# A change to a kernel

A Trainium2 kernel in Tile. Each change is traced through the code before it is run; then its result is given, and at the end why.

## The inputs

From the reference program:

~~~python
D_MODEL = 1024
BATCH = 1
SEQ = 512
DEPTH = 1
N_MIXERS = 4
CHUNK = 64
CONV_K = 5
PLE_DIM = 256
GDN_QK_HEADS = 8
GDN_V_HEADS = 16
GDN_HEAD_DIM = 128
GDN_KEY_WIDTH = GDN_QK_HEADS * GDN_HEAD_DIM
GDN_VAL_WIDTH = GDN_V_HEADS * GDN_HEAD_DIM
GDN_CONV_CH = 2 * GDN_KEY_WIDTH + GDN_VAL_WIDTH
GDN_IN = GDN_CONV_CH + GDN_VAL_WIDTH + 4 * GDN_V_HEADS
M2_D_INNER = 2 * D_MODEL
M2_HEAD_DIM = 64
M2_HEADS = M2_D_INNER // M2_HEAD_DIM
M2_GROUPS = 4
M2_HEADS_PER_GROUP = M2_HEADS // M2_GROUPS
M2_STATE = 128
M2_CONV_CH = M2_D_INNER + 2 * M2_GROUPS * M2_STATE
M2_IN = M2_D_INNER + M2_CONV_CH + 2 * M2_HEADS
HG_EXPAND = 128
HG_HEADS = D_MODEL // HG_EXPAND
HG_WIDTH = HG_HEADS * HG_EXPAND
HG_IN = 5 * HG_WIDTH
GLA_HEADS = 4
GLA_KEY_WIDTH = D_MODEL // 2
GLA_VAL_WIDTH = D_MODEL
GLA_K = GLA_KEY_WIDTH // GLA_HEADS
GLA_V = GLA_VAL_WIDTH // GLA_HEADS
GLA_GATE_RANK = 16
GLA_GATE_TEMP = 16.0
GLA_IN = 2 * GLA_KEY_WIDTH + 2 * GLA_VAL_WIDTH + 2 * GLA_GATE_RANK
~~~

The reference program's inputs, by name, type and shape:

~~~text
x: float32 [1, 512, 1024]
p: float32 [1, 1, 512, 256]
gdn_w_in: float32 [1, 1024, 6208]
gdn_conv_w: float32 [1, 5, 4096]
gdn_a_log: float32 [1, 2, 16]
gdn_dt_bias: float32 [1, 2, 16]
gdn_norm_w: float32 [1, 128]
gdn_w_out: float32 [1, 2048, 1024]
m2_w_in: float32 [0, 1024, 5184]
m2_conv_w: float32 [0, 5, 3072]
m2_conv_b: float32 [0, 3072]
m2_a_log: float32 [0, 2, 32]
m2_dt_bias: float32 [0, 2, 32]
m2_d: float32 [0, 32]
m2_norm_w: float32 [0, 2048]
m2_w_out: float32 [0, 2048, 1024]
hg_w_in: float32 [0, 1024, 5120]
hg_lb_logits: float32 [1, 1024]
hg_norm_w: float32 [0, 128]
hg_w_out: float32 [0, 1024, 1024]
gla_w_in: float32 [0, 1024, 3104]
gla_w_gk: float32 [0, 2, 16, 512]
gla_b_gk: float32 [0, 2, 512]
gla_norm_w: float32 [0, 256]
gla_w_out: float32 [0, 1024, 1024]
ln_g: float32 [1, 2, 1024]
ln_b: float32 [1, 2, 1024]
moe_w_group: float32 [1, 1024, 4]
moe_b_group: float32 [1, 4]
moe_w_router: float32 [1, 1024, 32]
moe_b_router: float32 [1, 32]
moe_w_gate: float32 [1, 4, 8, 1024, 256]
moe_w_up: float32 [1, 4, 8, 1024, 256]
moe_w_down: float32 [1, 4, 8, 256, 1024]
pe_w_gate: float32 [1, 1024, 1024]
pe_w_proj: float32 [1, 256, 1024]
~~~

## The kernel

This version passes the check below. Parts that the changes do not touch are left out, as marked.

~~~python
from contextlib import ExitStack
import concourse.bass as bass
import concourse.tile as tile
from concourse import mybir
from concourse._compat import with_exitstack
F32 = mybir.dt.float32
F32R = mybir.dt.float32r
BF16 = mybir.dt.bfloat16
I32 = mybir.dt.int32
AF = mybir.ActivationFunctionType
OP = mybir.AluOpType
AX = mybir.AxisListType
PSUM = bass.MemoryType.PSUM
P = 128
S = 512
D = 1024
KT = 8
NC_ = 4
NH = 16
NP = 8
ALPHA = 2.0 ** 0.25
EPS = 1e-6
LN_EPS = 1e-5
NEG = -1.0e30
VS = 2
RA = 8
RB = 4
WS = 3
@with_exitstack
def program(ctx: ExitStack, tc: tile.TileContext, a: dict, out: bass.AP, dbg=None):
    nc = tc.nc
    V, A, G, T = nc.vector, nc.scalar, nc.gpsimd, nc.tensor
    consts = ctx.enter_context(tc.tile_pool(name="consts", bufs=1, side="left"))
    psum = ctx.enter_context(tc.tile_pool(name="psum", bufs=2, space=PSUM))
    cst = consts.tile([P, 6, P], F32, name="cst")
    nc.sync.dma_start(cst, a["cst"])
    ident, UI, US, LI, LS, ones = (cst[:, i, :] for i in range(6))
    cvw = consts.tile([P, 32, 5], F32, name="cvw")
    nc.sync.dma_start(cvw, a["conv_w"])
    gdnv = consts.tile([P, 2, 32], F32, name="gdnv")
    nc.sync.dma_start(gdnv[:, 0], a["a_log"].to_broadcast([P, 32]))
    nc.sync.dma_start(gdnv[:, 1], a["dt_bias"].to_broadcast([P, 32]))
    nw = consts.tile([P, 1], F32, name="nw")
    nc.sync.dma_start(nw, a["norm_w"])
    negm = consts.tile([P, 2, P], F32, name="negm")
# ... lines 46 to 48 left out
    big = tl.enter_context(tc.tile_pool(name="big", bufs=1, side="left"))
    wp = tl.enter_context(tc.tile_pool(name="wp", bufs=4, side="left"))
    hd = tr.enter_context(tc.tile_pool(name="hd", bufs=4, side="right"))
    wk = tr.enter_context(tc.tile_pool(name="wk", bufs=2, side="right"))
    dramp = ctx.enter_context(tc.tile_pool(name="dramp", bufs=1, space=bass.MemoryType.DRAM))
    xh = big.tile([P, KT, S], F32R, name="xh")
    xl = big.tile([P, KT, S], F32R, name="xl")
    wab = big.tile([P, KT, 64], F32, name="wab")
    nc.sync.dma_start(wab, a["w_ab"])
    pab = psum.tile([P, NC_, 64], F32, name="pmisc")
    for kt in range(KT):
        xr = wk.tile([P, S], F32, name="cv", bufs=2)
# ... lines 61 to 66 left out
    sm = tr.enter_context(tc.tile_pool(name="sm", bufs=1, side="right"))
    def sq(n, shape=(P, NC_, 32)):
        return sm.tile(list(shape), F32, name=n)
# ... lines 70 to 73 left out
    V.tensor_scalar(beta, beta, 1.0, None, op0=OP.add)
    V.reciprocal(beta, beta)
    tmp4 = wk.tile([P, 4, NC_, 32], F32, name="cv")
    e1, u1, d1, m1 = (tmp4[:, i] for i in range(4))
    A.activation(e1, ax, AF.Abs)
    A.activation(e1, e1, AF.Exp, scale=-1.0)
    V.tensor_scalar(u1, e1, 1.0, None, op0=OP.add)
# ... lines 81 to 83 left out
    V.tensor_scalar(m1, d1, 0.0, None, op0=OP.is_equal)
# ... lines 85 to 89 left out
    V.tensor_scalar(ax, ax, 0.0, None, op0=OP.max)
# ... lines 91 to 98 left out
    pg = psum.tile([P, 3, NC_, 32], F32, name="pmisc")
# ... lines 100 to 104 left out
    gc = sq("gc")
    V.tensor_copy(gc, pg[:, 0])
    ngc = sq("ngc")
    V.tensor_scalar(ngc, gc, -1.0, None, op0=OP.mult)
    ptg = psum.tile([32, NC_, P], F32, name="pmisc")
    for c in range(NC_):
        T.transpose(ptg[:, c], gc[:, c], ident)
    gcT = sm.tile([32, NC_, P], F32, name="gcT")
    V.tensor_copy(gcT, ptg)
    gcd = dramp.tile([32, NC_, P], F32, name="gcd")
    nc.sync.dma_start(gcd, gcT)
    A.activation(egc, pg[:, 0], AF.Exp)
    A.activation(egr, pg[:, 1], AF.Exp)
    A.activation(egl, pg[:, 2], AF.Exp)
    V.tensor_scalar(negc, egc, -1.0, None, op0=OP.mult)
    nq2 = sq("nq2", (P, NC_, NP))
    nk2 = sq("nk2", (P, NC_, NP))
    rk2 = sq("rk2", (P, NC_, NP))
    nk = sq("nk", (P, NC_, NP))
    sc = sq("sc")
    scd = sq("scd")
    mark = {}
    def after(ins, gate):
        if gate is not None:
            tc.add_manual_dep(ins.ins, gate.ins.name, mybir.DependencyInfo(
                mybir.DependencyClass.NoSync, mybir.DependencyReason.DATA), reason="order")
    def project(src, parts, gate=None):
        ps = psum.tile([P, S], F32, name="pin")
        nk_ = len(parts)
        for k0 in range(0, nk_, 4):
            wr = wp.tile([P, 4, P], F32, name="wr", bufs=2)
            nc.sync.dma_start(wr, src[:, k0:k0 + 4])
            wh = wp.tile([P, 4, P], F32R, name="wh")
            A.activation(wh, wr, AF.Copy)
            wl = wp.tile([P, 4, P], F32R, name="wl")
# ... lines 140 to 150 left out
    def inproj(m, gate=None):
        return project(a["w_in"][m], xparts, gate)
    def conv_silu(ps, m, dst):
        y = wk.tile([P, S], F32, name="cv")
        A.activation(y, ps, AF.Copy, scale=cvw[:, m, 2:3])
        for j, (lo, hi) in ((0, (2, 512)), (1, (1, 512)), (3, (0, 511)), (4, (0, 510))):
            V.scalar_tensor_tensor(y[:, lo:hi], ps[:, lo + j - 2:hi + j - 2], cvw[:, m, j:j + 1],
                                   y[:, lo:hi], op0=OP.mult, op1=OP.add)
        A.activation(dst, y, AF.Silu)
    kcm, qcm, ktm, nv, kk, kq = {}, {}, {}, {}, {}, {}
    def do_k(p, gate=None):
        ps = inproj(8 + p, gate)
        kcm[p] = hd.tile([P, S], F32, name="kcm")
        conv_silu(ps, 8 + p, kcm[p])
        pt = psum.tile([P, NC_, P], F32, name="pmisc")
        for c in range(NC_):
            T.transpose(pt[:, c], kcm[p][:, c * P:(c + 1) * P], ident)
        ktm[p] = hd.tile([P, NC_, P], F32, name="ktm")
        A.activation(ktm[p], pt, AF.Copy)
        scr = wk.tile([P, P], F32, name="scr")
# ... lines 171 to 173 left out
        pk = psum.tile([P, NC_, P], F32, name="pmisc")
# ... lines 175 to 177 left out
        kk[p] = hd.tile([P, NC_, P], F32, name="kk", bufs=2)
        A.activation(kk[p], pk, AF.Copy)
    def do_q(p, gate=None):
        ps = inproj(p, gate)
        qcm[p] = hd.tile([P, S], F32, name="qcm")
        conv_silu(ps, p, qcm[p])
        pt = psum.tile([P, NC_, P], F32, name="pmisc")
        for c in range(NC_):
            T.transpose(pt[:, c], qcm[p][:, c * P:(c + 1) * P], ident)
        scr = wk.tile([P, P], F32, name="scr")
        for c in range(NC_):
            A.activation(scr, pt[:, c], AF.Square, accum_out=nq2[:, c, p:p + 1])
        pk = psum.tile([P, NC_, P], F32, name="pmisc")
        for c in range(NC_):
            T.matmul(pk[:, c], kcm[p][:, c * P:(c + 1) * P], qcm[p][:, c * P:(c + 1) * P],
                     start=(c == 0), stop=True, skip_group_check=True)
        kq[p] = hd.tile([P, NC_, P], F32, name="kq", bufs=2)
        A.activation(kq[p], pk, AF.Copy)
    def do_v(h, gate=None):
        ps = inproj(16 + h, gate)
        vc = wk.tile([P, S], F32, name="vc", bufs=1)
        conv_silu(ps, 16 + h, vc)
        pt = psum.tile([P, NC_, P], F32, name="pmisc")
        for c in range(NC_):
            T.transpose(pt[:, c], vc[:, c * P:(c + 1) * P], ident)
        if h % 2 == 0:
            nv[h // 2] = hd.tile([P, NC_, 2, P], F32, name="nv", bufs=3)
        V.tensor_tensor(nv[h // 2][:, :, h % 2], pt,
                        nk[:, :, h // 2:h // 2 + 1].to_broadcast([P, NC_, P]), op=OP.mult)
    def norms(qt):
        ps = slice(2 * qt, 2 * qt + 2)
        V.tensor_scalar(nk2[:, :, ps], nk2[:, :, ps], EPS, None, op0=OP.add)
        V.reciprocal(rk2[:, :, ps], nk2[:, :, ps])
        A.activation(nk[:, :, ps], nk2[:, :, ps], AF.Sqrt)
        for d in range(2):
            for e in range(2):
                hs = slice(16 * d + 4 * qt + e, 16 * d + 4 * qt + 4, 2)
                V.tensor_mul(sc[:, :, hs], beta[:, :, hs], rk2[:, :, ps])
                V.tensor_mul(scd[:, :, hs], sc[:, :, hs], egr[:, :, hs])
    def batch(qt):
        E, AT = {}, {}
        for d in range(2):
            E[d] = ab_pool.tile([P, 16, P], F32, name="E")
            AT[d] = ab_pool.tile([P, 16, P], F32, name="AT")
            u0 = 16 * d + 4 * qt
            for c in range(NC_):
                dc = wk.tile([P, 4, P], F32, name="dc", bufs=3)
                nc.sync.dma_start(dc, gcd[u0:u0 + 4, c, :][None].to_broadcast([P, 4, P]))
                G.tensor_tensor(dc, dc, negm[:, d:d + 1].to_broadcast([P, 4, P]), op=OP.add)
                for u in range(4):
                    A.activation(dc[:, u], dc[:, u], AF.Exp, bias=ngc[:, c, u0 + u:u0 + u + 1])
                for pl in range(2):
                    p = 2 * qt + pl
                    V.tensor_tensor(AT[d][:, 4 * c + 2 * pl:4 * c + 2 * pl + 2], dc[:, 2 * pl:2 * pl + 2],
                                    kq[p][:, c:c + 1].to_broadcast([P, 2, P]), op=OP.mult)
                    for e in range(2):
                        hh = 16 * d + 2 * p + e
                        V.scalar_tensor_tensor(E[d][:, 4 * c + 2 * pl + e], dc[:, 2 * pl + e],
                                               sc[:, c, hh:hh + 1], kk[p][:, c], op0=OP.mult, op1=OP.mult)
        def diag(f):
            for d in range(2):
                for b in range(4):
                    q = 2 * d + b // 2
                    f(d, b, slice(32 * b, 32 * b + 32), slice(32 * q, 32 * q + 32),
                      slice(16 * (b % 2), 16 * (b % 2) + 16))
        Nc = sol.tile([P, 32, 32], F32, name="NE")
        diag(lambda d, b, s, q, u: A.activation(Nc[q, u], E[d][s, :, s], AF.Copy, scale=-1.0))
        X = sol.tile([P, 32, 32], F32, name="YT")
        tmp = sol.tile([P, 16 * 16], F32, name="tmp")
        Ni = Nc.rearrange("p u i -> p i u")
        V.transpose(X[:64], Ni[:64])
        V.transpose(X[64:].rearrange("p a b -> p b a"), Ni[64:])
# ... lines 250 to 256 left out
        Ec = sol.tile([P, 32, 32], F32, name="NE")
        Tc = sol.tile([P, 32, 32], F32, name="Tc")
# ... lines 259 to 264 left out
        T32 = sol.tile([P, 16, 32], F32, name="T32")
        T64 = sol.tile([P, 16, 64], F32, name="T64")
        def back(d, b, s, q, u):
            A.activation(E[d][s, :, s], Ec[q, u], AF.Copy)
            if b % 2 == d:
                V.tensor_copy(T32[s], Tc[q, u])
            if b // 2 == d:
                o = 32 * (b % 2)
                V.tensor_copy(T64[s, :, o:o + 32], Tc[q, u])
                if b % 2 == d:
                    G.memset(T64[s, :, 32 - o:64 - o], 0.0)
        diag(back)
        return E, AT, T32, T64
    def merge(qt, d, Ed, T32, T64):
        def blocks(b):
            f, s = (2 * b, 2 * b + 1) if d == 0 else (2 * b + 1, 2 * b)
            return slice(32 * f, 32 * f + 32), slice(32 * s, 32 * s + 32)
        pq = psum.tile([P, 16, 32], F32, name="ps1")
        Q = wk.tile([P, 16, 32], F32, name="Q")
        for u in range(16):
            for b in range(2):
                f, s = blocks(b)
                i = T.matmul(pq[s, u], Ed[f, u, s], T32[f, u], start=True, stop=True, skip_group_check=True)
                mark.setdefault(("m", qt), i)
        for b in range(2):
            f, s = blocks(b)
            A.activation(Q[s], pq[s], AF.Copy, scale=-1.0)
        pe = psum.tile([P, 16, 32], F32, name="ps2")
        for u in range(16):
            for b in range(2):
                f, s = blocks(b)
                T.matmul(pe[f, u], Q[s, u], Ed[s, u, s], start=True, stop=True, skip_group_check=True)
                if b == d:
                    T.matmul(pe[s, u], Ed[s, u, s], Q[s, u], start=True, stop=True, skip_group_check=True)
        for b in range(2):
            f, s = blocks(b)
            A.activation(Ed[f, :, s], pe[f], AF.Copy)
            if b == d:
                o = f.start % 64
                V.tensor_copy(T64[s, :, o:o + 32], pe[s])
        f, s = (slice(0, 64), slice(64, 128)) if d == 0 else (slice(64, 128), slice(0, 64))
        for n in range(2):
            us = slice(8 * n, 8 * n + 8)
            pq = psum.tile([P, 8, 64], F32, name="ps1")
            Q = wk.tile([P, 8, 64], F32, name="Q")
            for u in range(8):
                T.matmul(pq[s, u], Ed[f, 8 * n + u, s], T64[f, 8 * n + u], start=True, stop=True,
                         skip_group_check=True)
            A.activation(Q[s], pq[s], AF.Copy, scale=-1.0)
            pe = psum.tile([P, 8, 64], F32, name="ps2")
            for u in range(8):
                T.matmul(pe[f, u], Q[s, u], Ed[s, 8 * n + u, s], start=True, stop=True,
                         skip_group_check=True)
            A.activation(Ed[f, us, s], pe[f], AF.Copy)
    oacc = {}
    def scan(qt, E, AT):
        st = {}
        for pl in range(2):
            oacc[2 * qt + pl] = hd.tile([P, NC_, 2, P], F32, name="oacc", bufs=2)
        for n in range(NC_):
            last = n == NC_ - 1
            for pl in range(2):
                for d in range(2):
                    c = n if d == 0 else NC_ - 1 - n
                    fresh = n < 2
                    p = 2 * qt + pl
                    h0 = 16 * d + 2 * p
                    cs = slice(c * P, (c + 1) * P)
                    us = 4 * c + 2 * pl
                    oa = oacc[p][:, c]
                    if n:
                        p1 = psum.tile([P, 2, 2, P], F32, name="ps1")
                        T.matmul(p1[:, 0], kcm[p][:, cs], st[p, d], start=True, stop=True, skip_group_check=True)
                        T.matmul(p1[:, 1], qcm[p][:, cs], st[p, d], start=True, stop=True, skip_group_check=True)
                        r = wk.tile([P, 2, P], F32, name="r", bufs=3)
                        for e in range(2):
                            V.scalar_tensor_tensor(r[:, e], p1[:, 0, e], negc[:, c, h0 + e:h0 + e + 1],
                                                   nv[p][:, c, e], op0=OP.mult, op1=OP.add)
                        for e in range(2):
                            ec = egc[:, c, h0 + e:h0 + e + 1]
                            if fresh:
                                A.activation(oa[:, e], p1[:, 1, e], AF.Copy, scale=ec)
                            else:
                                V.scalar_tensor_tensor(oa[:, e], p1[:, 1, e], ec, oa[:, e], op0=OP.mult, op1=OP.add)
                    else:
                        r = nv[p][:, c]
                    p2 = psum.tile([P, 2, P], F32, name="ps2")
                    for e in range(2):
                        T.matmul(p2[:, e], E[d][:, us + e], r[:, e], start=True, stop=True, skip_group_check=True)
                    w = wk.tile([P, 2, P], F32, name="w", bufs=3)
                    wd = wk.tile([P, 2, P], F32, name="wd", bufs=3)
                    if not last:
                        V.tensor_tensor(wd, p2, scd[:, c, h0:h0 + 2, None].to_broadcast([P, 2, P]), op=OP.mult)
                    for e in range(2):
                        A.activation(w[:, e], p2[:, e], AF.Copy, scale=sc[:, c, h0 + e:h0 + e + 1])
                    if not last:
                        p4 = psum.tile([P, 2, P], F32, name="ps2")
                        T.matmul(p4, ktm[p][:, c], wd, start=True, stop=True)
                        s2 = wk.tile([P, 2, P], F32, name="st", bufs=6)
                        if n:
                            for e in range(2):
                                V.scalar_tensor_tensor(s2[:, e], st[p, d][:, e], egl[:, c, h0 + e:h0 + e + 1],
                                                       p4[:, e], op0=OP.mult, op1=OP.add)
                        else:
                            A.activation(s2, p4, AF.Copy)
                        st[p, d] = s2
                    p3 = psum.tile([P, 2, P], F32, name="ps1")
                    for e in range(2):
                        mark["s", qt] = T.matmul(p3[:, e], AT[d][:, us + e], w[:, e], start=True, stop=True,
                                                 skip_group_check=True)
                    if n == 0:
                        A.activation(oa, p3, AF.Copy)
                    else:
                        V.tensor_add(oa, p3, oa)
    ozd = dramp
    z_dram = [ozd.tile([P, S], F32, name=f"zd{h}") for h in range(NH)]
    oz_dram = [ozd.tile([P, S], F32, name=f"ozd{h}") for h in range(NH)]
    def finish(p, sink=None):
        oa = oacc[p]
        ms = wk.tile([P, NC_, 2], F32, name="ms")
        scr = wk.tile([P, P], F32, name="scr")
        for c in range(NC_):
            for e in range(2):
                V.scalar_tensor_tensor(scr, oa[:, c, e], 1.0, oa[:, c, e], op0=OP.mult, op1=OP.mult,
                                       accum_out=ms[:, c, e:e + 1])
        rq2 = wk.tile([P, NC_, 1], F32, name="rq2")
        V.tensor_scalar(rq2[:, :, 0], nq2[:, :, p], EPS, 1.0 * P, op0=OP.add, op1=OP.mult)
        V.reciprocal(rq2, rq2)
        f = wk.tile([P, NC_, 2], F32, name="ff")
        V.scalar_tensor_tensor(f, ms, 1.0 / P, rq2.to_broadcast([P, NC_, 2]), op0=OP.mult, op1=OP.mult)
        V.tensor_scalar(f, f, EPS, None, op0=OP.add)
        V.reciprocal(f, f)
        V.tensor_tensor(f, f, rq2.to_broadcast([P, NC_, 2]), op=OP.mult)
        A.activation(f, f, AF.Sqrt)
        for e in range(2):
            h = 2 * p + e
            pt = psum.tile([P, NC_, P], F32, name="pmisc")
            for c in range(NC_):
                A.activation(oa[:, c, e], oa[:, c, e], AF.Copy, scale=f[:, c, e:e + 1])
                T.transpose(pt[:, c], oa[:, c, e], ident)
            zs = wk.tile([P, S], F32, name="zs")
            nc.sync.dma_start(zs, z_dram[h])
            V.scalar_tensor_tensor(zs, pt.rearrange("p c t -> p (c t)"), nw, zs, op0=OP.mult, op1=OP.mult)
            if sink is None:
                nc.sync.dma_start(oz_dram[h], zs)
            else:
                oh, ol = sink[e]
                A.activation(oh, zs, AF.Copy)
                V.tensor_tensor(ol, zs, oh.bitcast(F32), op=OP.subtract)
    def do_z(h, gate=None):
        ps = inproj(32 + h, gate)
        zs = wk.tile([P, S], F32, name="zs")
        A.activation(zs, ps, AF.Silu)
        nc.sync.dma_start(z_dram[h], zs)
    ab_pool = tl.enter_context(tc.tile_pool(name="ab_pool", bufs=2, side="left"))
    sol = tl.enter_context(tc.tile_pool(name="sol", bufs=1, side="left"))
    def products(qt, gate=None):
        for p in (2 * qt, 2 * qt + 1):
            do_k(p, gate)
            do_q(p, gate)
        norms(qt)
    products(0)
    zt = list(range(NH))
    xacc_d = dramp.tile([P, NC_, D], F32, name="xacc")
    for qt in range(4):
        E, AT, T32, T64 = batch(qt)
        if qt:
            for p in (2 * qt - 2, 2 * qt - 1):
                finish(p)
        for h in range(4 * qt, 4 * qt + 4):
            do_v(h)
        for d in range(2):
            merge(qt, d, E[d], T32, T64)
        scan(qt, E, AT)
        if qt < 3:
            products(qt + 1)
        for h in zt[:4]:
            do_z(h)
        zt = zt[4:]
        if qt == 3:
            oh8 = big.tile([P, KT, S], F32R, name="xh")
            ol8 = big.tile([P, KT, S], F32R, name="xl")
            ov = [(oh8[:, h], ol8[:, h]) for h in range(8)]
            for n in ("kcm", "qcm", "ktm"):
                ov.append(tuple(hd.tile([P, S], F32R, name=n) for _ in range(2)))
            o2 = hd.tile([P, 2, S], F32R, name="nv", bufs=3)
            ov.append((o2[:, 0], o2[:, 1]))
            for h, (oh, ol) in enumerate(ov):
                o = wk.tile([P, S], F32, name="zs")
# ... lines 454 to 456 left out
            for m in range(8):
                ps = project(a["w_out"][m], ov)
                yc = wk.tile([P, S], F32, name="cv")
                A.activation(yc, ps, AF.Copy)
                pt = psum.tile([P, NC_, P], F32, name="pin")
                for c in range(NC_):
                    T.transpose(pt[:, c], yc[:, c * P:(c + 1) * P], ident)
                xm = wk.tile([P, NC_, P], F32, name="zs")
# ... lines 465 to 468 left out
    per = ctx.enter_context(tc.tile_pool(name="per", bufs=1, side="left", reuse_waits="tile"))
    e0, e1 = ExitStack(), ExitStack()
    p0 = e0.enter_context(tc.tile_pool(name="p0", bufs=1, side="left", reuse_waits="tile"))
    p1 = e1.enter_context(tc.tile_pool(name="p1", bufs=1, side="left", reuse_waits="tile"))
    x1h = per.tile([P, NC_, D], F32R, name="x1h")
    x1l = per.tile([P, NC_, D], F32R, name="x1l")
    ROW = per.tile([P, 272], F32, name="ROW")
    nc.sync.dma_start(ROW, a["rows"].to_broadcast([P, 272]))
    DESC, Q1, IO256 = ROW[:, 0:8], ROW[:, 8:16], ROW[:, 16:272]
    VAL = per.tile([P, 8, 3], F32, name="VAL")
    nc.sync.dma_start(VAL, a["val"])
    x1 = p0.tile([P, NC_, D], F32, name="x1")
    nc.sync.dma_start(x1, xacc_d)
    oh4 = p1.tile([P, 4, S], F32R, name="oh4")
    ol4 = p1.tile([P, 4, S], F32R, name="ol4")
    woh = p1.tile([P, 4, D], F32R, name="woh")
    wol = p1.tile([P, 4, D], F32R, name="wol")
    for h in range(4):
        wr = p1.tile([P, D], F32, name="wor")
# ... lines 488 to 494 left out
    ringA = rA.enter_context(tc.tile_pool(name="ringA", bufs=RA, side="right", reuse_waits="tile"))
    rts = ExitStack()
    rt = rts.enter_context(tc.tile_pool(name="rt", bufs=1, side="right", reuse_waits="tile"))
    x1d = dramp.tile([S, D], F32, name="x1d")
    yd = dramp.tile([2 * S, D], F32, name="yd")
    def layernorm(dst, src, gb, pool):
        bs = pool.tile([P, 2, 6], F32, name="bs", bufs=2)
        for j in range(2):
            V.bn_stats(bs[:, j], src[:, j * 512:(j + 1) * 512])
        mv = pool.tile([P, 2], F32, name="mv", bufs=2)
        V.bn_aggr(mv, bs)
        rs = pool.tile([P, 2], F32, name="rs", bufs=2)
# ... lines 507 to 513 left out
    rx = rxs.enter_context(tc.tile_pool(name="rx", bufs=1, side="right", reuse_waits="tile"))
    lng = rx.tile([P, 2, D], F32, name="lng")
    nc.sync.dma_start(lng, a["ln"][:, 0:2].to_broadcast([P, 2, D]))
    wr = rx.tile([P, KT, 36], F32, name="wr")
    nc.sync.dma_start(wr, a["w_rt"])
    br = rt.tile([P, 1, 36], F32, name="br")
    nc.sync.dma_start(br, a["b_rt"].to_broadcast([P, 1, 36]))
    plg = psum.tile([P, NC_, 36], F32, name="ps2")
    for i, c in enumerate((1, 2, 0, 3)):
        ps = [psum.tile([P, 512], F32, name="ps1" if i % 2 else "pin") for _ in range(2)]
# ... lines 524 to 531 left out
        xT = rx.tile([P, KT, P], F32, name="xT", bufs=2)
        for n in range(2):
            pt = psum.tile([P, 4, P], F32, name="pmisc")
# ... lines 535 to 548 left out
    def rtile(shape, name, dt=F32, pool=None):
        return (pool or rt).tile([P] + list(shape), dt, name=name)
    lg = rtile((NC_, 36), "lg")
    V.tensor_tensor(lg, plg, br.to_broadcast([P, NC_, 36]), op=OP.add)
    gl = lg[:, :, 0:4]
    elog = lg[:, :, 4:36].rearrange("p c (g e) -> p c e g", g=4)
    IO32 = IO256[:, 0:32]
    def first_max(src, n, nm):
        mx = rtile((NC_, 1), "mx" + nm)
        V.tensor_reduce(mx[:, :, 0], src, axis=AX.X, op=OP.max)
        oh = rtile((NC_, n), "oh" + nm)
        V.tensor_tensor(oh, src, mx.to_broadcast([P, NC_, n]), op=OP.is_equal)
        V.tensor_tensor(oh, oh, DESC[:, None, 8 - n:8].to_broadcast([P, NC_, n]), op=OP.mult)
        km = rtile((NC_, 1), "km" + nm)
        V.tensor_reduce(km[:, :, 0], oh, axis=AX.X, op=OP.max)
        V.tensor_tensor(oh, oh, km.to_broadcast([P, NC_, n]), op=OP.is_equal)
        return mx, oh
# ... lines 566 to 569 left out
    V.tensor_reduce(el, et, axis=AX.X, op=OP.add)
# ... lines 571 to 573 left out
    OH = rtile((2, NC_, 32), "OH")
# ... lines 575 to 583 left out
    prk = psum.tile([P, NC_ + 1, 32], F32, name="ps2")
# ... lines 585 to 587 left out
        for cc in range(c):
# ... lines 589 to 594 left out
    V.tensor_scalar(ci, ci, 5, None, op0=OP.arith_shift_right)
# ... lines 596 to 600 left out
    def of_token(tab, nm, tmp):
        r = rtile((2, NC_), nm)
        V.tensor_tensor(tmp, OH, tab[:, None].to_broadcast([P, 2, NC_, 32]), op=OP.mult)
        V.tensor_reduce(r, tmp, axis=AX.X, op=OP.add)
        return r
# ... lines 606 to 628 left out
    V.scalar_tensor_tensor(sel, b_, 3.0, tpre, op0=OP.add, op1=OP.add)
    dsel = rtile((2, NC_), "dsel")
    V.tensor_sub(dsel, tg, sel)
    V.scalar_tensor_tensor(dsel, b_, 0.0, dsel, op0=OP.is_equal, op1=OP.mult)
    V.tensor_add(sel, sel, dsel)
    main = rtile((2, NC_), "main")
    V.tensor_scalar(main, sel, 8.0, None, op0=OP.is_lt)
    sl = rtile((2, NC_), "sl")
    V.scalar_tensor_tensor(sl, sel, 32.0, u_, op0=OP.mult, op1=OP.add)
    gid = rtile((2, NC_), "gid")
    V.scalar_tensor_tensor(gid, tq, 256.0, sl, op0=OP.mult, op1=OP.add)
    V.scalar_tensor_tensor(gid, gid, 1.0, main, op0=OP.add, op1=OP.mult)
    sq_ = per.tile([P, 8, 8], F32, name="sq_")
# ... lines 642 to 648 left out
    V.tensor_reduce(jr, jf, axis=AX.X, op=OP.add)
    jsel = per.tile([P, 8, 4], I32, name="jsel")
# ... lines 651 to 653 left out
    V.tensor_tensor(ge, gl, gm.to_broadcast([P, NC_, 4]), op=OP.subtract)
# ... lines 655 to 661 left out
    V.scalar_tensor_tensor(den, e2, 1.0, gp, op0=OP.add, op1=OP.mult)
    V.reciprocal(cw[:, 0], den[:, :, 0])
    V.tensor_mul(cw[:, 1], cw[:, 0], e2[:, :, 0])
    def table(hot, cols, nm):
# ... lines 666 to 668 left out
        ip = psum.tile([P, 3, 16], F32, name="ps2")
# ... lines 670 to 675 left out
        if nm == "o":
            gi = per.tile([P, 16], I32, name="gidx")
# ... lines 678 to 681 left out
        V.scalar_tensor_tensor(gf, yf, 1.0e5, gf, op0=OP.mult, op1=OP.add)
        yi = per.tile([P, 16], I32, name="yidx" + nm)
        V.tensor_scalar(yi, gf, -512.0, None, op0=OP.add)
        return (gi if nm == "o" else None), yi
    def flat(t):
        return t.rearrange("p k c -> p (k c)")
    def table_main():
        sec = rtile((2, NC_), "sec")
        V.tensor_scalar(sec, sel, 4.0, None, op0=OP.is_ge)
# ... lines 691 to 693 left out
        V.scalar_tensor_tensor(col, tq, 2.0, sec, op0=OP.mult, op1=OP.add)
        V.scalar_tensor_tensor(col, col, 1.0, main, op0=OP.add, op1=OP.mult)
# ... lines 696 to 703 left out
    NL = 16
    def table_over():
        lim = rtile((1, 32), "lim")
        V.tensor_scalar(lim, pre, -32.0, 160.0, op0=OP.mult, op1=OP.add)
        V.tensor_scalar(lim, lim, 32.0, None, op0=OP.max)
# ... lines 709 to 711 left out
        V.tensor_scalar(nbi, nb, 0.0, 127.0, op0=OP.max, op1=OP.add)
        V.tensor_scalar(nbi, nbi, 7, None, op0=OP.arith_shift_right)
# ... lines 714 to 724 left out
        ntot = per.tile([P, 1], I32, name="ntot")
# ... lines 726 to 733 left out
        V.tensor_reduce(ef, le, axis=AX.X, op=OP.add)
        ei = rtile((NL,), "ei", I32)
        V.tensor_copy(ei, ef)
        elist = per.tile([P, 2, NL], I32, name="elist")
# ... lines 738 to 746 left out
        of = rtile((2, 2, NC_), "of")
# ... lines 748 to 757 left out
    pj_d = dramp.tile([P, NC_, D], F32, name="pjd")
    with tc.tile_pool(name="pjp", bufs=1, side="left", reuse_waits="tile") as pjp:
        pT = pjp.tile([P, 2, S], F32, name="pT")
        nc.sync.dma_start(pT, a["pT"])
        wpj = pjp.tile([P, 2, D], F32, name="wpj")
        nc.sync.dma_start(wpj, a["pe_p"])
        for c in range(NC_):
            pj = pjp.tile([P, D], F32, name="pj", bufs=2)
            for n in range(2):
                ps = psum.tile([P, 512], F32, name="pin")
# ... lines 768 to 774 left out
    ringB = t2.enter_context(tc.tile_pool(name="ringB", bufs=RB, side="left", reuse_waits="tile"))
    ek = t2.enter_context(tc.tile_pool(name="ek", bufs=2, side="left", reuse_waits="tile"))
    ET = mybir.EngineType
    ROLE = (ET.DVE, ET.DVE, ET.DVE, ET.Activation)
    def select(q):
        At = ek.tile([P, NC_, 256], F32R, name="At", bufs=1)
        for c in range(NC_):
            a0 = ek.tile([P, 256], F32, name="a0", bufs=1)
            V.tensor_scalar(a0, IO256, sq_[:, q, c:c + 1], None, op0=OP.is_equal)
            V.scalar_tensor_tensor(At[:, c], IO256, sq_[:, q, 4 + c:5 + c], a0, op0=OP.is_equal, op1=OP.add)
        xgT = ek.tile([P, KT, 256], F32, name="xgT")
        for k2 in range(4):
            pt = psum.tile([P, 2, 256], F32, name="pmisc")
# ... lines 788 to 795 left out
    def stage(w, js):
        ws = ek.tile([P, 4, 512], F32, name="ws", bufs=WS)
        for p in range(4):
            src = w[:, bass.ds(js[p], 1)]
            if ROLE[p] == ET.DVE:
                V.tensor_copy(ws[:, p:p + 1], src)
            else:
                A.activation(ws[:, p:p + 1], src, AF.Copy)
        return ws
    def quad(ps, l, w, first, last):
        for j in range(4):
            T.matmul(ps[32 * j:32 * j + 32], l[:, 32 * j:32 * j + 32], w[:, j], start=first, stop=last,
                     skip_group_check=True)
    def hidden(pg, pool):
        h = pool.tile([P, 256], F32, name="h")
        A.activation(h, pg[:, 0:256], AF.Silu)
        V.tensor_mul(h, h, pg[:, 256:512])
        pt = psum.tile([P, 2, P], F32, name="pmisc")
        for f in range(2):
            T.transpose(pt[:, f], h[:, f * P:(f + 1) * P], ident)
        hT = pool.tile([P, 2, P], F32, name="hT", bufs=4)
        V.tensor_copy(hT, pt)
        return hT
    def scatter(y, iy):
        nc.gpsimd.indirect_dma_start(out=yd[:, :], out_offset=bass.IndirectOffsetOnAxis(ap=iy, axis=0),
                                     in_=y, in_offset=None, bounds_check=2 * S - 1, oob_is_err=False)
    xgT = select(0)
    yidx = table_main()
    for q in range(8):
        js = [nc.values_load(jsel[0:1, q, p:p + 1], engines=[ROLE[p]], min_val=0, max_val=3) for p in range(4)]
        pg = [psum.tile([P, 512], F32, name="ps1" if q % 2 else "pin") for _ in range(2)]
        for kt in range(KT):
            w = ringA.tile([P, 4, 512], F32, name="w")
# ... lines 829 to 837 left out
        y = [ek.tile([P, D], F32, name="y", bufs=2) for _ in range(2)]
        for n in range(2):
            py = [psum.tile([P, 512], F32, name="ps2") for _ in range(2)]
            for f in range(2):
                w = ringB.tile([P, 4, 512], F32, name="w")
# ... lines 843 to 850 left out
    pw = ctx.enter_context(tc.tile_pool(name="pw", bufs=1, side="right", reuse_waits="tile"))
    wgh = pw.tile([P, KT, D], F32R, name="wgh")
    wgl = pw.tile([P, KT, D], F32R, name="wgl")
    for kt in range(KT):
        w = pw.tile([P, D], F32, name="wgr", bufs=2)
# ... lines 856 to 859 left out
    with tc.tile_pool(name="ovp", bufs=2, side="left", reuse_waits="tile") as vp:
        nv_ = nc.values_load(ntot[0:1, 0:1], min_val=0, max_val=NL)
        with tc.For_i(0, nv_, 1) as i:
            q = nc.values_load(elist[0:1, 0, bass.ds(i, 1)], min_val=0, max_val=7)
            j = nc.values_load(elist[0:1, 1, bass.ds(i, 1)], min_val=0, max_val=3)
            ii = vp.tile([P, 2], I32, name="ii", bufs=1)
            V.tensor_copy(ii[:, 0:1], gidx[:, bass.ds(i, 1)])
            V.tensor_copy(ii[:, 1:2], oidx[:, bass.ds(i, 1)])
            xg = vp.tile([P, D], F32, name="xg", bufs=1)
            nc.gpsimd.indirect_dma_start(out=xg, out_offset=None, in_=x1d[:, :],
                                         in_offset=bass.IndirectOffsetOnAxis(ap=ii[:, 0:1], axis=0))
            xgT = vp.tile([P, KT, P], F32, name="xgT", bufs=1)
            for n in range(2):
                pt = psum.tile([P, 4, P], F32, name="pmisc")
# ... lines 874 to 876 left out
            pg = psum.tile([P, 512], F32, name="pin")
            for kt in range(KT):
                w = vp.tile([P, 1, 512], F32, name="w", bufs=4)
# ... lines 880 to 882 left out
            y = vp.tile([P, D], F32, name="y", bufs=1)
            for n in range(2):
                py = psum.tile([P, 512], F32, name="ps2")
                for f in range(2):
                    w = vp.tile([P, 1, 512], F32, name="w", bufs=4)
# ... lines 888 to 892 left out
    pp = ctx.enter_context(tc.tile_pool(name="pp", bufs=2, side="left", reuse_waits="tile"))
    lng2 = pp.tile([P, 2, D], F32, name="lng", bufs=1)
    nc.sync.dma_start(lng2, a["ln"][:, 2:4].to_broadcast([P, 2, D]))
    for c in range(NC_):
        xr = pp.tile([P, D], F32, name="xr")
        nc.sync.dma_start(xr, x1d[c * P:(c + 1) * P, :])
        pj = pp.tile([P, D], F32, name="pj")
        nc.sync.dma_start(pj, pj_d[:, c])
        ys = pp.tile([P, 2, D], F32, name="ys")
        for k in range(2):
            nc.sync.dma_start(ys[:, k], yd[k * S + c * P:k * S + (c + 1) * P, :])
        x2 = pp.tile([P, D], F32, name="x2")
        V.tensor_scalar(x2, xr, ALPHA, None, op0=OP.mult)
# ... lines 906 to 908 left out
        xh2 = pp.tile([P, KT, P], F32R, name="xh2")
        xl2 = pp.tile([P, KT, P], F32R, name="xl2")
        for n in range(2):
            pt = psum.tile([P, 4, P], F32, name="pmisc")
# ... lines 913 to 917 left out
        for n in range(2):
            ns = slice(512 * n, 512 * n + 512)
            pg = psum.tile([P, 512], F32, name="pin")
# ... lines 921 to 924 left out
            sg = pp.tile([P, 512], F32, name="sg")
# ... lines 926 to 969 left out
def kernel(**inputs):
    import concourse.bacc as bacc
    from concourse.bass_utils import run_bass_kernel_spmd
    nc = bacc.Bacc("TRN2", target_bir_lowering=False, num_devices=1)
    arrays = {f"in_{k}": v for k, v in host_inputs(inputs).items()}
    aps = {k[3:]: nc.dram_tensor(k, v.shape, mybir.dt.from_np(v.dtype), kind="ExternalInput").ap()
           for k, v in arrays.items()}
    out = nc.dram_tensor("out_0", (S, D), F32, kind="ExternalOutput").ap()
    with tile.TileContext(nc, schedule_with_timeline_sim=True) as tc:
        program(tc, aps, out)
    r = run_bass_kernel_spmd(nc, [arrays], core_ids=[0])
    return r.results[0]["out_0"].reshape(1, S, D)
~~~

## The check

Each version is built for the chip and then run in the instruction-level simulator with its race detector on. The run must end, and the outputs must be finite and agree with the reference within bounds. A version can fail by a data race, a semaphore race, a deadlock, NaN or inf, wrong values, a read of memory that it has not written, or a refusal by the build. The simulator fills memory that was never written with NaN and refuses most reads of bytes that still belong to an earlier tile. Tile gives a tile its slot at its first write; tiles of one tag take their slots in the order in which the code first writes them, while other ready work may be reordered; a deadlock over slots is found when the kernel is built. The race detector takes semaphore waits and drains, with what follows from them, as order. Queue order serves between TensorE's matmuls and transposes, except in the row-tile case below; on another engine it does not order a compute instruction's write after an earlier compute instruction's read, whatever the distance. It also counts as data races, when nothing orders them, two engines on one PSUM bank and 32-partition quadrant, reads included; two matmuls from different row tiles of one tiling mode into one bank and quadrant; and two Pool instructions in which different Q7 cores both read or both write the same 16 partitions, the cores being counted from each operand's start partition. A wait on an engine's compute instruction covers its earlier compute instructions. Most reads of SBUF or PSUM bytes last written under another tensor's name are refused, padding included.

## Change 1, to the kernel above

~~~diff
--- before.py
+++ after.py
@@ -53,7 +53,7 @@
     dramp = ctx.enter_context(tc.tile_pool(name="dramp", bufs=1, space=bass.MemoryType.DRAM))
     xh = big.tile([P, KT, S], F32R, name="xh")
     xl = big.tile([P, KT, S], F32R, name="xl")
-    wab = big.tile([P, KT, 64], F32, name="wab")
+    wab = wp.tile([P, KT, 64], F32, name="wr", bufs=2)
     nc.sync.dma_start(wab, a["w_ab"])
     pab = psum.tile([P, NC_, 64], F32, name="pmisc")
     for kt in range(KT):
@@ -109,7 +109,7 @@
     ptg = psum.tile([32, NC_, P], F32, name="pmisc")
     for c in range(NC_):
         T.transpose(ptg[:, c], gc[:, c], ident)
-    gcT = sm.tile([32, NC_, P], F32, name="gcT")
+    gcT = wk.tile([32, NC_, P], F32, name="cv")
     V.tensor_copy(gcT, ptg)
     gcd = dramp.tile([32, NC_, P], F32, name="gcd")
     nc.sync.dma_start(gcd, gcT)
@@ -117,6 +117,17 @@
     A.activation(egr, pg[:, 1], AF.Exp)
     A.activation(egl, pg[:, 2], AF.Exp)
     V.tensor_scalar(negc, egc, -1.0, None, op0=OP.mult)
+    def diag(f):
+        for d in range(2):
+            for b in range(4):
+                q = 2 * d + b // 2
+                f(d, b % 2, slice(32 * b, 32 * b + 32), slice(32 * q, 32 * q + 32))
+    gcj = sm.tile([P, 16, NC_, 2], F32, name="gcj")
+    diag(lambda d, w, s, q: V.tensor_copy(gcj[q, :, :, w], gc[s, :, 16 * d:16 * d + 16].rearrange("p c h -> p h c")))
+    negb = sm.tile([P, 1, 32], F32, name="negb")
+    for q in range(4):
+        s = slice(32 * q, 32 * q + 32)
+        V.tensor_copy(negb[s, 0], negm[s, q // 2, s])
     nq2 = sq("nq2", (P, NC_, NP))
     nk2 = sq("nk2", (P, NC_, NP))
     rk2 = sq("rk2", (P, NC_, NP))
@@ -214,34 +225,30 @@
                 hs = slice(16 * d + 4 * qt + e, 16 * d + 4 * qt + 4, 2)
                 V.tensor_mul(sc[:, :, hs], beta[:, :, hs], rk2[:, :, ps])
                 V.tensor_mul(scd[:, :, hs], sc[:, :, hs], egr[:, :, hs])
-    def batch(qt):
-        E, AT = {}, {}
-        for d in range(2):
-            E[d] = ab_pool.tile([P, 16, P], F32, name="E")
-            AT[d] = ab_pool.tile([P, 16, P], F32, name="AT")
-            u0 = 16 * d + 4 * qt
-            for c in range(NC_):
-                dc = wk.tile([P, 4, P], F32, name="dc", bufs=3)
-                nc.sync.dma_start(dc, gcd[u0:u0 + 4, c, :][None].to_broadcast([P, 4, P]))
-                G.tensor_tensor(dc, dc, negm[:, d:d + 1].to_broadcast([P, 4, P]), op=OP.add)
-                for u in range(4):
-                    A.activation(dc[:, u], dc[:, u], AF.Exp, bias=ngc[:, c, u0 + u:u0 + u + 1])
-                for pl in range(2):
-                    p = 2 * qt + pl
-                    V.tensor_tensor(AT[d][:, 4 * c + 2 * pl:4 * c + 2 * pl + 2], dc[:, 2 * pl:2 * pl + 2],
-                                    kq[p][:, c:c + 1].to_broadcast([P, 2, P]), op=OP.mult)
-                    for e in range(2):
-                        hh = 16 * d + 2 * p + e
-                        V.scalar_tensor_tensor(E[d][:, 4 * c + 2 * pl + e], dc[:, 2 * pl + e],
-                                               sc[:, c, hh:hh + 1], kk[p][:, c], op0=OP.mult, op1=OP.mult)
-        def diag(f):
-            for d in range(2):
-                for b in range(4):
-                    q = 2 * d + b // 2
-                    f(d, b, slice(32 * b, 32 * b + 32), slice(32 * q, 32 * q + 32),
-                      slice(16 * (b % 2), 16 * (b % 2) + 16))
+    def solve(qt):
         Nc = sol.tile([P, 32, 32], F32, name="NE")
-        diag(lambda d, b, s, q, u: A.activation(Nc[q, u], E[d][s, :, s], AF.Copy, scale=-1.0))
+        for q in range(4):
+            u0, t0 = 16 * (q // 2) + 4 * qt, 64 * (q % 2)
+            nc.sync.dma_start(Nc[32 * q:32 * q + 32].rearrange("p (h c w) i -> p h c (w i)", h=4, c=4),
+                              gcd[u0:u0 + 4, :, t0:t0 + 64][None].to_broadcast([32, 4, NC_, 64]))
+        kkc = sol.tile([P, 2, NC_, 2, 32], F32, name="kkc")
+        nsc = sol.tile([P, 4, NC_, 2], F32, name="nsc")
+        def gather(d, w, s, q):
+            for pl in range(2):
+                G.tensor_copy(kkc[q, pl, :, w], kk[2 * qt + pl][s, :, s])
+            G.tensor_scalar(nsc[q, :, :, w], sc[s, :, 16 * d + 4 * qt:16 * d + 4 * qt + 4]
+                            .rearrange("p c h -> p h c"), -1.0, None, op0=OP.mult)
+        diag(gather)
+        G.tensor_tensor(Nc, Nc, gcj[:, 4 * qt:4 * qt + 4].rearrange("p h c w -> p (h c w)")[:, :, None]
+                        .to_broadcast([P, 32, 32]), op=OP.subtract)
+        G.tensor_tensor(Nc, Nc, negb.to_broadcast([P, 32, 32]), op=OP.add)
+        A.activation(Nc, Nc, AF.Exp)
+        for pl in range(2):
+            N2 = Nc[:, 16 * pl:16 * pl + 16].rearrange("p (e c w) i -> p e (c w i)", e=2, c=4)
+            V.tensor_tensor(N2, N2, kkc[:, pl:pl + 1].rearrange("p o c w i -> p o (c w i)").to_broadcast([P, 2, 256]),
+                            op=OP.mult)
+        V.tensor_tensor(Nc, Nc, nsc.rearrange("p h c w -> p (h c w)")[:, :, None].to_broadcast([P, 32, 32]),
+                        op=OP.mult)
         X = sol.tile([P, 32, 32], F32, name="YT")
         tmp = sol.tile([P, 16 * 16], F32, name="tmp")
         Ni = Nc.rearrange("p u i -> p i u")
@@ -262,66 +269,101 @@
         V.transpose(Ei[64:], Xt[64:])
         V.transpose(Ti[:64], Xt[:64])
         V.transpose(Ti[64:], X[64:])
-        T32 = sol.tile([P, 16, 32], F32, name="T32")
-        T64 = sol.tile([P, 16, 64], F32, name="T64")
-        def back(d, b, s, q, u):
-            A.activation(E[d][s, :, s], Ec[q, u], AF.Copy)
+        T32 = sol.tile([P, NC_, 4, 32], F32, name="T32")
+        T64 = sol.tile([P, NC_, 4, 64], F32, name="T64")
+        def back(d, w, s, q):
+            b = s.start // 32
+            src = Tc[q].rearrange("p (h c w) i -> p w c h i", h=4, c=4)[:, w]
             if b % 2 == d:
-                V.tensor_copy(T32[s], Tc[q, u])
+                V.tensor_copy(T32[s], src)
             if b // 2 == d:
-                o = 32 * (b % 2)
-                V.tensor_copy(T64[s, :, o:o + 32], Tc[q, u])
-                if b % 2 == d:
-                    G.memset(T64[s, :, 32 - o:64 - o], 0.0)
+                o = 32 * w
+                V.tensor_copy(T64[s, :, :, o:o + 32], src)
+                if w == d:
+                    G.memset(T64[s, :, :, 32 - o:64 - o], 0.0)
         diag(back)
-        return E, AT, T32, T64
-    def merge(qt, d, Ed, T32, T64):
-        def blocks(b):
+        return Ec, T32, T64
+    def build(qt, hf, Ec, T32, T64):
+        E = ab_pool.tile([P, 16, P], F32, name="E")
+        AT = ab_pool.tile([P, 16, P], F32, name="AT")
+        c0 = (2 * hf, 2 - 2 * hf)
+        for d in range(2):
+            u0 = 16 * d + 4 * qt
+            for cc in range(2):
+                c = c0[d] + cc
+                dc = wk.tile([P, 4, P], F32, name="dc", bufs=3)
+                nc.sync.dma_start(dc, gcd[u0:u0 + 4, c, :][None].to_broadcast([P, 4, P]))
+                G.tensor_tensor(dc, dc, negm[:, d:d + 1].to_broadcast([P, 4, P]), op=OP.add)
+                for u in range(4):
+                    A.activation(dc[:, u], dc[:, u], AF.Exp, bias=ngc[:, c, u0 + u:u0 + u + 1])
+                for pl in range(2):
+                    p = 2 * qt + pl
+                    k = 8 * d + 4 * cc + 2 * pl
+                    V.tensor_tensor(AT[:, k:k + 2], dc[:, 2 * pl:2 * pl + 2],
+                                    kq[p][:, c:c + 1].to_broadcast([P, 2, P]), op=OP.mult)
+                    for e in range(2):
+                        hh = 16 * d + 2 * p + e
+                        V.scalar_tensor_tensor(E[:, k + e], dc[:, 2 * pl + e],
+                                               sc[:, c, hh:hh + 1], kk[p][:, c], op0=OP.mult, op1=OP.mult)
+        def back(d, w, s, q):
+            src = Ec[q].rearrange("p (h c w) i -> p w c h i", h=4, c=4)[:, w, c0[d]:c0[d] + 2]
+            A.activation(E[s, 8 * d:8 * d + 8, s].rearrange("p (c h) i -> p c h i", c=2), src, AF.Copy)
+        diag(back)
+        def blocks(d, b):
             f, s = (2 * b, 2 * b + 1) if d == 0 else (2 * b + 1, 2 * b)
             return slice(32 * f, 32 * f + 32), slice(32 * s, 32 * s + 32)
         pq = psum.tile([P, 16, 32], F32, name="ps1")
         Q = wk.tile([P, 16, 32], F32, name="Q")
-        for u in range(16):
+        for d in range(2):
+            for u in range(8):
+                for b in range(2):
+                    f, s = blocks(d, b)
+                    T.matmul(pq[s, 8 * d + u], E[f, 8 * d + u, s], T32[f, c0[d] + u // 4, u % 4],
+                             start=True, stop=True, skip_group_check=True)
+        for d in range(2):
+            ds = slice(8 * d, 8 * d + 8)
             for b in range(2):
-                f, s = blocks(b)
-                i = T.matmul(pq[s, u], Ed[f, u, s], T32[f, u], start=True, stop=True, skip_group_check=True)
-                mark.setdefault(("m", qt), i)
-        for b in range(2):
-            f, s = blocks(b)
-            A.activation(Q[s], pq[s], AF.Copy, scale=-1.0)
+                f, s = blocks(d, b)
+                A.activation(Q[s, ds], pq[s, ds], AF.Copy, scale=-1.0)
         pe = psum.tile([P, 16, 32], F32, name="ps2")
-        for u in range(16):
+        for d in range(2):
+            for u in range(8 * d, 8 * d + 8):
+                for b in range(2):
+                    f, s = blocks(d, b)
+                    T.matmul(pe[f, u], Q[s, u], E[s, u, s], start=True, stop=True, skip_group_check=True)
+                    if b == d:
+                        T.matmul(pe[s, u], E[s, u, s], Q[s, u], start=True, stop=True, skip_group_check=True)
+        for d in range(2):
+            ds = slice(8 * d, 8 * d + 8)
             for b in range(2):
-                f, s = blocks(b)
-                T.matmul(pe[f, u], Q[s, u], Ed[s, u, s], start=True, stop=True, skip_group_check=True)
+                f, s = blocks(d, b)
+                A.activation(E[f, ds, s], pe[f, ds], AF.Copy)
                 if b == d:
-                    T.matmul(pe[s, u], Ed[s, u, s], Q[s, u], start=True, stop=True, skip_group_check=True)
-        for b in range(2):
-            f, s = blocks(b)
-            A.activation(Ed[f, :, s], pe[f], AF.Copy)
-            if b == d:
-                o = f.start % 64
-                V.tensor_copy(T64[s, :, o:o + 32], pe[s])
-        f, s = (slice(0, 64), slice(64, 128)) if d == 0 else (slice(64, 128), slice(0, 64))
-        for n in range(2):
-            us = slice(8 * n, 8 * n + 8)
-            pq = psum.tile([P, 8, 64], F32, name="ps1")
-            Q = wk.tile([P, 8, 64], F32, name="Q")
+                    o = f.start % 64
+                    V.tensor_copy(T64[s, c0[d]:c0[d] + 2, :, o:o + 32],
+                                  pe[s, ds].rearrange("p (c h) i -> p c h i", c=2))
+        fs = ((slice(0, 64), slice(64, 128)), (slice(64, 128), slice(0, 64)))
+        pq = psum.tile([P, 8, 64], F32, name="ps1")
+        Q = wk.tile([P, 8, 64], F32, name="Q")
+        for d, (f, s) in enumerate(fs):
             for u in range(8):
-                T.matmul(pq[s, u], Ed[f, 8 * n + u, s], T64[f, 8 * n + u], start=True, stop=True,
+                T.matmul(pq[s, u], E[f, 8 * d + u, s], T64[f, c0[d] + u // 4, u % 4], start=True, stop=True,
                          skip_group_check=True)
-            A.activation(Q[s], pq[s], AF.Copy, scale=-1.0)
-            pe = psum.tile([P, 8, 64], F32, name="ps2")
+        A.activation(Q, pq, AF.Copy, scale=-1.0)
+        pe = psum.tile([P, 8, 64], F32, name="ps2")
+        for d, (f, s) in enumerate(fs):
             for u in range(8):
-                T.matmul(pe[f, u], Q[s, u], Ed[s, 8 * n + u, s], start=True, stop=True,
-                         skip_group_check=True)
-            A.activation(Ed[f, us, s], pe[f], AF.Copy)
+                T.matmul(pe[f, u], Q[s, u], E[s, 8 * d + u, s], start=True, stop=True, skip_group_check=True)
+        for d, (f, s) in enumerate(fs):
+            A.activation(E[f, 8 * d:8 * d + 8, s], pe[f], AF.Copy)
+        return E, AT
     oacc = {}
-    def scan(qt, E, AT):
-        st = {}
-        for pl in range(2):
-            oacc[2 * qt + pl] = hd.tile([P, NC_, 2, P], F32, name="oacc", bufs=2)
-        for n in range(NC_):
+    st = {}
+    def steps(qt, hf, E, AT):
+        if hf == 0:
+            for pl in range(2):
+                oacc[2 * qt + pl] = hd.tile([P, NC_, 2, P], F32, name="oacc", bufs=2)
+        for n in (2 * hf, 2 * hf + 1):
             last = n == NC_ - 1
             for pl in range(2):
                 for d in range(2):
@@ -330,7 +372,7 @@
                     p = 2 * qt + pl
                     h0 = 16 * d + 2 * p
                     cs = slice(c * P, (c + 1) * P)
-                    us = 4 * c + 2 * pl
+                    us = 8 * d + 4 * (c % 2) + 2 * pl
                     oa = oacc[p][:, c]
                     if n:
                         p1 = psum.tile([P, 2, 2, P], F32, name="ps1")
@@ -350,7 +392,7 @@
                         r = nv[p][:, c]
                     p2 = psum.tile([P, 2, P], F32, name="ps2")
                     for e in range(2):
-                        T.matmul(p2[:, e], E[d][:, us + e], r[:, e], start=True, stop=True, skip_group_check=True)
+                        T.matmul(p2[:, e], E[:, us + e], r[:, e], start=True, stop=True, skip_group_check=True)
                     w = wk.tile([P, 2, P], F32, name="w", bufs=3)
                     wd = wk.tile([P, 2, P], F32, name="wd", bufs=3)
                     if not last:
@@ -370,8 +412,7 @@
                         st[p, d] = s2
                     p3 = psum.tile([P, 2, P], F32, name="ps1")
                     for e in range(2):
-                        mark["s", qt] = T.matmul(p3[:, e], AT[d][:, us + e], w[:, e], start=True, stop=True,
-                                                 skip_group_check=True)
+                        T.matmul(p3[:, e], AT[:, us + e], w[:, e], start=True, stop=True, skip_group_check=True)
                     if n == 0:
                         A.activation(oa, p3, AF.Copy)
                     else:
@@ -424,23 +465,27 @@
             do_q(p, gate)
         norms(qt)
     products(0)
-    zt = list(range(NH))
+    sv = solve(0)
+    for h in range(4):
+        do_v(h)
+    eA = build(0, 0, *sv)
     xacc_d = dramp.tile([P, NC_, D], F32, name="xacc")
     for qt in range(4):
-        E, AT, T32, T64 = batch(qt)
-        if qt:
-            for p in (2 * qt - 2, 2 * qt - 1):
-                finish(p)
-        for h in range(4 * qt, 4 * qt + 4):
-            do_v(h)
-        for d in range(2):
-            merge(qt, d, E[d], T32, T64)
-        scan(qt, E, AT)
+        eB = build(qt, 1, *sv)
+        steps(qt, 0, *eA)
         if qt < 3:
             products(qt + 1)
-        for h in zt[:4]:
+        steps(qt, 1, *eB)
+        if qt < 3:
+            sv = solve(qt + 1)
+            for h in range(4 * qt + 4, 4 * qt + 8):
+                do_v(h)
+            eA = build(qt + 1, 0, *sv)
+        for h in range(4 * qt, 4 * qt + 4):
             do_z(h)
-        zt = zt[4:]
+        if qt < 3:
+            for p in (2 * qt, 2 * qt + 1):
+                finish(p)
         if qt == 3:
             oh8 = big.tile([P, KT, S], F32R, name="xh")
             ol8 = big.tile([P, KT, S], F32R, name="xl")
~~~

### Trace

1. The hunks, in order.
- `wab` moves from `big` to tag `wr` of `wp` (bufs=2).
- `gcT` moves from `sm` to tag `cv` of `wk`.
- `diag` is hoisted and passes `w = b % 2`. New `sm` tiles are `gcj` [128,16,4,2] and `negb` [128,1,32], both written by VectorE.
- `batch` becomes `solve`. `Nc` (tag `NE`) is filled by DMA from `gcd`. New `sol` tiles `kkc` and `nsc` are written by GpSimd.
- `T32` and `T64` become 4-D. `build` makes one `E` and one `AT` per half with both directions inside. `pq` (ps1) and `pe` (ps2) now hold d=0 and d=1 together.
- `scan` becomes `steps(qt, hf)`, and `st` outlives the call.
- `us = 8*d + 4*(c%2) + 2*pl`, and `E`, `AT` lose the `[d]` index.
- The main loop is reordered.

2. Moved tiles and space. `wab` is 8·64·4 = 2048 B and `wr` is 4·128·4 = 2048 B, so the slot size stays. `gcT` is 4·128·4 = 2048 B, equal to `cv`. The additions are 512 + 128 + 2048 + 128 = 2816 B against 4096 B removed, so SBUF use falls. The last readers of `wab` and `tmp4` are partly in left-out lines. In the printed lines `gcT` is read only by `dma_start(gcd, gcT)`, which needs no slot of `cv`.

3. Can the new order starve a tag?
- `E`, `AT` (2 slots): build(0,0), build(0,1), then build(1,0) after steps(0,0) has released the first.
- `kk`, `kq` (2): `products(qt+1)` follows `build(qt, 1)`, the last reader.
- `kcm`, `qcm`, `ktm` (4): two pairs of the current `qt` plus two of the next make 4.
- `nv` (3): `do_v` for qt+1 follows `steps(qt, 1)`.
- `oacc` (2): `finish` closes trip qt before `steps(qt+1, 0)`.
- `NE` (1): `Ec` is last read in `build(qt, 1)`, before `solve(qt+1)`.
- `st` (6): four live and one new make 5.
Every release precedes the next first write in program order, so no cycle forms.

4. Writers before readers. `finish(p)` reads `z_dram[2p+e]`, heads 4qt..4qt+3, and `do_z` stores them just above. `gcj[q,:,:,w]` has eight calls covering (q,w) = (0,0),(0,1),(1,0),(1,1) for d=0 and q=2,3 for d=1. `kkc` and `nsc` get the same cover. The four DMAs fill `Nc`, each with 4·4·64 = 1024 elements per partition, with the partition on dim 0. `T32[f]` is read at quadrants 0,2 for d=0 and 1,3 for d=1, which `b % 2 == d` writes. `T64[0:64]` for d=0 has two diagonal blocks, the memset block `[0:32, 32:64]`, and `[32:64, 0:32]` copied from `pe[s, ds]` for chunks `c0[d]`, the chunks read next. All are covered.

5. Indices. For hf=0, `c0 = (0, 2)`: steps n=0,1 use c=0,1 for d=0 and c=3,2 for d=1. For hf=1, `c0 = (2, 0)`: n=2,3 use c=2,3 and c=1,0. `c0` is even, so `cc = c % 2` and `us` equals `k`. `Nc` holds exp(gc_i − gc_j + mask)·kk·(−sc), the negated diagonal block of `E`, with units ordered (h c w), and both `back` functions unpack `(h c w)`. The solve body between them is left out.

6. Operand legality. The new GpSimd operands `kk`, `sc`, `kkc`, `nsc`, `Nc`, `gcj`, `negb` are all SBUF. The new two-input VectorE products start both inputs at partition 0. `G.tensor_copy(kkc[q, pl, :, w], kk[..][s, :, s])` has, for d=0 and b=1, input at partition 32 and output at 0. Whether GpSimd accepts differing starts, the Trainium skill does not say, so a refusal stays a small open risk. On Q7 cores: each `kkc[q]` and `nsc[q]` is always written from the same start, and each `kk[s]` is always read from the same start. The neighbouring 128-partition `G.tensor_tensor(Nc, ...)` touches partitions 32–47 through core 2 where `gather` uses core 0, in other tensors. If that counts at all, it is also a data race.

7. First 32-wide PSUM stage. `pq` [128,16,32] f32 is 2048 B, one bank. The row tile is `f` and the output quadrant is `s`: d=0 gives 0→1 and 2→3, d=1 gives 1→0 and 3→2. Each quadrant has one row tile, so queue order suffices.

8. Second 32-wide stage. `pe` [128,16,32] is again one bank. Both operands `Q[s, u]` and `E[s, u, s]` start at `s`, so the row tile is `s`.
- d=0, b=0 (f=0, s=1): `pe[f, u]` is row 1→quadrant 0, and since `b == d`, `pe[s, u]` is row 1→quadrant 1.
- d=0, b=1 (f=2, s=3): row 3→quadrant 2.
- d=1, b=0 (f=1, s=0): `pe[f, u]` is row 0→quadrant 1.
- d=1, b=1 (f=3, s=2): row 2→quadrant 3, and `pe[s, u]` is row 2→quadrant 2.
Quadrant 1 is written by row tile 1 (u=0..7) and row tile 0 (u=8..15). Quadrant 2 is written by row tile 3 (u=0..7) and row tile 2 (u=8..15). The old `merge` allocated one `pe` per direction, where each quadrant had a single row tile. All of these matmuls are 32×32 tiles, one tiling mode. The Trainium skill, "PSUM — Partial Sum Buffer", states that different row tiles may not access one bank together, that software must synchronise them, and that disjoint columns of the same bank and quadrant still collide.

9. Does a wait separate u=7 from u=8? The d=1 matmuls read `Q[s, 8:16]`, written by `A.activation(Q[s, ds], pq[s, ds], ...)`, which waits on the `pq` matmuls. They also read `E[s, u, s]`, written in `back` earlier still. Neither chain passes through a d=0 write of `pe`. The evacuations of `pe` come after both directions in the code, so they cannot sit between. The columns are disjoint, both writers are TensorE, and Tile gives such a pair queue order only, which the check rejects across row tiles. The pair is unordered in build(0,0) and recurs in all eight builds.

10. Remaining PSUM places. The ScalarE and VectorE reads of `pe` now meet in quadrants 1 and 2, and Tile serialises two engines on one bank of a tile. In the 64-wide stage `pq` gets rows 0–63→partitions 64–127 and rows 64–127→partitions 0–63, and `pe` the reverse, one row tile per quadrant. `A.activation(Q, pq, ...)` reads the whole bank, whose halves are both written for u=0..7. Every matmul has `start=True`, so nothing accumulates on cleared bits.

11. Weighing. Slots, coverage and indices close. The GpSimd partition shift of step 6 is a possible earlier refusal that no stated rule supports. The row-tile conflict of steps 8 and 9 follows from printed lines and needs an incidental wait in each of eight builds to vanish. The run should stop in build(0,0) at `T.matmul(pe[f, u], Q[s, u], E[s, u, s], ...)` for u=8, reported as a data race on the `pe` bank, quadrant 1.

Verdict before the run: it fails with a data race (chance of passing: 5 in 100).

### Result

The version failed with a data race.

~~~text
PsumBankConflict: PSUM bank conflict (core 0): PE WRITE(ps2_960) and the earlier PE WRITE(ps2_960) both use PSUM bank 6, partitions 32-63, and nothing orders them: the earlier instruction is PE instruction #385 and engine PE is only synchronized with PE instructions through #362. PSUM collision: two Tensor Engine matmuls from different row tiles (stationary operands at SBUF partitions 32 and 0, tiling mode 32x32) write the same PSUM bank quadrant (partitions 32-63 and 32-63) without ordering. The PE array runs different row tiles of one tiling mode concurrently; on trn2 this is NRT error 1004 (PSUM_COLLISION) at 4 or more fp32 columns per matmul and silently wrong sums at 1-2 columns.
Prior Instruction I-983 :  PE Matmult out=[dt.float32@ps2_960_set+16608:[[512, 32], [1, 32]]] in=[dt.float32@Q_923_set+16608:[[512, 32], [1, 32]], dt.float32@E_860_set+66464:[[2048, 32], [1, 32]]] start_tensor_calc=True stop_tensor_calc=True tile_size=(32, 32) tile_position=(32, 32) 
Current Instruction I-985 :  PE Matmult wait:S[Activation_49]>=137 out=[dt.float32@ps2_960_set+16640:[[512, 32], [1, 32]]] in=[dt.float32@E_860_set+1024:[[2048, 32], [1, 32]], dt.float32@Q_923_set+256:[[512, 32], [1, 32]]] start_tensor_calc=True stop_tensor_calc=True tile_size=(32, 32) tile_position=(0, 32) 
~~~

## Trying a fix

Steps 8 and 9 found this fault. The message's `ps2_960` is the shared `pe`: I-983 writes partitions 32-63 from tile position (32, 32), and I-985 writes them from (0, 32), its stationary operand at partition 0. PE #385 lies beyond the synchronized #362.

~~~diff
--- before.py
+++ after.py
@@ -326,6 +326,6 @@
                 f, s = blocks(d, b)
                 A.activation(Q[s, ds], pq[s, ds], AF.Copy, scale=-1.0)
-        pe = psum.tile([P, 16, 32], F32, name="ps2")
         for d in range(2):
+            pe = psum.tile([P, 16, 32], F32, name="ps2")
             for u in range(8 * d, 8 * d + 8):
                 for b in range(2):
@@ -334,5 +334,4 @@
                     if b == d:
                         T.matmul(pe[s, u], E[s, u, s], Q[s, u], start=True, stop=True, skip_group_check=True)
-        for d in range(2):
             ds = slice(8 * d, 8 * d + 8)
             for b in range(2):
~~~

Each direction gets its own one-bank `pe`, with one row tile per written quadrant. The two slots of `ps2` suffice: the 64-wide `pe` reuses the first after its evacuations, which cover every written block, so no slot cycle forms and PSUM space is unchanged. Only written columns are read. The remaining risk is a fault hidden behind this one: Pool accesses from differing start partitions in later `solve` calls, or left-out code meeting the new order. Chance of passing: 70 in 100.

The patched version passed the check.

The run confirms that a separate `pe` for each direction removes the reported conflict, here in the simulator only, not on a chip. The patch cures the fault, in quadrant 2 as well, where the run had not yet reported one. Both directions stay in one `build`. It gives up the shared bank: a second `ps2` tile is needed, and the 64-wide `pe` must wait for a slot. No other printed stage needs mending.

## Why change 1 failed

Two TensorE matmuls from different row tiles of one tiling mode need an order before they write the same PSUM bank and quadrant; the Trainium skill, "PSUM — Partial Sum Buffer", says so. The old `merge` had the same pattern of matmuls but one `pe` per direction, hence one row tile per quadrant. At 32 columns a chip would likely raise an error when the two overlap (not run).

The trace in hindsight. Steps 8 and 9 decided it and hold. The quadrant 2 conflict of step 8 was not reported, since the run stopped first. Step 6 left open the GpSimd partition shift and the Q7 cores: the build accepted the shift and the patched version keeps those lines and passed, which says nothing of the chip. Steps 2 and 5 rested partly on left-out lines and said so.

To carry over. When a change merges matmul loops that had separate PSUM tiles into one single-bank tile, list for every small matmul the start partition of its operands and the quadrant of its output. Where matmuls of one tiling mode write one quadrant of the bank from different row tiles, a wait or an explicit drain must order the writes.
